# A change to a kernel

A Trainium2 kernel in Tile. Each change is traced through the code before it is run; then its result is given, and at the end why.

## The inputs

From the reference program:

~~~python
D_MODEL = 1024
BATCH = 1
SEQ = 512
DEPTH = 2
HEAD_DIM = 64
GROUP_HEADS = 4
GROUP_WIDTH = GROUP_HEADS * HEAD_DIM
N_GROUPS = 4
MIX_WIDTH = N_GROUPS * GROUP_WIDTH
BLOCK = 128
NEG_INF = -1e30
FOX_H = GROUP_HEADS
FOX_BIAS_INIT = 3.0
MLA_H = GROUP_HEADS
MLA_Q_RANK = D_MODEL // 4
MLA_KV_RANK = D_MODEL // 8
MLA_NOPE = HEAD_DIM
MLA_ROPE = HEAD_DIM // 2
MLA_V = HEAD_DIM
ROPE_THETA = 10000.0
SB_H = GROUP_HEADS
SWA_H = GROUP_HEADS
SWA_KV_H = 2
WINDOW = 128
D_FF = ((8 * D_MODEL + 767) // 768) * 256
ALPHA = (2.0 * DEPTH) ** 0.25
BETA = (8.0 * DEPTH) ** -0.25
SPLIT_SIZES = (
    FOX_H * HEAD_DIM, FOX_H * HEAD_DIM, FOX_H * HEAD_DIM, FOX_H,
    MLA_Q_RANK, MLA_KV_RANK, MLA_ROPE,
    SB_H * HEAD_DIM, SB_H * HEAD_DIM, SB_H * HEAD_DIM,
    SWA_H * HEAD_DIM, SWA_KV_H * HEAD_DIM, SWA_KV_H * HEAD_DIM,
)
IN_WIDTH = sum(SPLIT_SIZES)
MIX_WIDTH_2 = D_MODEL
DA_WIDTH = MIX_WIDTH_2 // 2
SC_WIDTH = MIX_WIDTH_2 // 4
DA_HEAD_DIM = 64
Q_BLOCK = 128
def setup_inputs(seed=0):
    out = dict(first_inputs(seed))
    for name, value in second_inputs(seed + 1).items():
        if name != "x":
            out[name + "_2"] = value
    return out
def setup_inputs(seed=0):
    import zlib
    import numpy as np
    out = dict(_drawn_inputs(seed))
    spreads = {}
    factors = {'fox_b_f': 26.392,
     'mla_g_q': 8.0,
     'mla_g_kv': 4.183,
     'swa_sinks': 3.68,
     'mix_g': 2.832,
     'ffn1_norm_2': 4.28,
     'lam_k1_2': 5.857,
     'lam_k2_2': 8.0,
     'subln_gain_2': 20.45,
     'lru_conv_b_2': 13.626,
     'lru_ba_2': 170.939,
     'lru_bx_2': 64.0,
     'ffn2_norm_2': 6.345,
     'final_norm_2': 21.102,
     'mix_norm_2': 3.077,
     'lru_wa_2': 3.109}
    for name, (base, spread) in spreads.items():
        noise = np.random.default_rng([zlib.crc32(name.encode()), seed]).standard_normal(out[name].shape)
        drawn = base * np.exp(spread * noise) if base else spread * noise
        out[name] = __import__('jax').numpy.asarray(drawn.astype(out[name].dtype))
    for name, factor in factors.items():
        out[name] = (out[name] * factor).astype(out[name].dtype)
    return out
~~~

## The kernel

This version passes the check below. Parts that the changes do not touch are left out, as marked.

~~~python
import math
from contextlib import ExitStack
import numpy as np
import concourse.bass as bass
import concourse.tile as tile
from concourse import mybir
from concourse._compat import with_exitstack
F32 = mybir.dt.float32
F32R = mybir.dt.float32r
BF16 = mybir.dt.bfloat16
I32 = mybir.dt.int32
AF = mybir.ActivationFunctionType
ALU = mybir.AluOpType
AX = mybir.AxisListType
P = 128
S = 512
D = 1024
ND = D // P
NB = S // P
# ... lines 20 to 24 left out
HALF = S // 2
# ... lines 26 to 30 left out
def _constants():
# ... lines 32 to 44 left out
    cos, sin = np.cos(ang).T, np.sin(ang).T
# ... lines 46 to 69 left out
def model_kernel(ctx: ExitStack, tc: tile.TileContext, A: dict, out: bass.AP, n1=DEPTH, n2=DEPTH):
    nc = tc.nc
    V, T, SC, G = nc.vector, nc.tensor, nc.scalar, nc.gpsimd
    gp = ctx.enter_context(tc.tile_pool(name="gp", bufs=1))
    wp = ctx.enter_context(tc.tile_pool(name="wp", bufs=1))
    tp = ctx.enter_context(tc.tile_pool(name="tp", bufs=1))
    sp = ctx.enter_context(tc.tile_pool(name="sp", bufs=3))
    pp = ctx.enter_context(tc.tile_pool(name="pp", bufs=1, space=bass.MemoryType.PSUM))
    dp = ctx.enter_context(tc.tile_pool(name="dp", bufs=1, space=bass.MemoryType.DRAM))
    ctx.enter_context(tc.manual_schedule(engines={mybir.EngineType.PE}))
    banks = {"mm": [0, 1, 2, 3], "sc": [4, 5]}
    held = {}
    def in_turn(kind, name):
        i = next(i for i in banks[kind] if i not in held.values())
        banks[kind].remove(i)
        banks[kind].append(i)
# ... lines 86 to 92 stand in the diff
        for key in keys:
            del held[key]
    def mmt(name="mm"):
        return in_turn("mm", name)
    def sct(name="sc"):
        return in_turn("sc", name)
    def more_scores():
        assert not held and len(banks["mm"]) == 4
        banks["sc"] += banks["mm"][2:]
        del banks["mm"][2:]
    def more_sums(first):
        n = slice(0, 2) if first else slice(2, 4)
        banks["mm"] = banks["sc"][n] + banks["mm"]
        del banks["sc"][n]
    def ptt():
        return pp.tile([P, 512], F32, tag="pt", bufs=1, name="pt")
    def pvt(name="pv"):
        return pp.tile([P, 512], F32, tag="pv", bufs=1, name=name)
    def tmp(name="tmp"):
        return tp.tile([P, 512], F32, tag="tmp", bufs=6, name=name)
    pend = []
    def tick(us, run=False):
        for p in pend:
            p[0] -= us
        while run and pend and pend[0][0] <= 0:
            pend.pop(0)[1]()
# ... lines 119 to 124 stand in the diff
    gp.tile([P, 96], F32, name="lead")
    sp.tile([P, 40], F32, name="foot", bufs=1)
    X = gp.tile([P, ND, S], F32, name="X")
    XH = gp.tile([P, ND, S], F32R, name="XH")
    XL = gp.tile([P, ND, S], F32R, name="XL")
    SA = gp.tile([P, S], F32, name="SA")
    SQ = gp.tile([P, S], F32, name="SQ")
    BC = SA
    ident = gp.tile([P, P], F32, name="ident")
    nc.sync.dma_start(ident, A["c_ident"])
    def wchunk(w, r0, nkt, c0, ncol, split=True, parts=1, place=None):
        raw = wp.tile([P, 1056], F32, tag="raw", bufs=3, name="raw")
        rv = raw[:, :nkt * ncol].rearrange("p (k c) -> p k c", k=nkt)
        nc.sync.dma_start(rv, w[r0:r0 + nkt * P, c0:c0 + ncol].rearrange("(k p) c -> p k c", p=P))
        if not split:
            return rv
        hv, lv = place if place is not None else wsplit(nkt, ncol)
        if place is None:
            SC.copy(hv, rv)
        for i in range(0, nkt, nkt // parts):
            ks = slice(i, i + nkt // parts)
            if place is not None:
                SC.copy(hv[:, ks], rv[:, ks])
            V.tensor_sub(lv[:, ks], rv[:, ks], hv[:, ks].bitcast(F32))
        return hv, lv
# ... lines 150 to 154 left out
    def mm3(ps, wh, wl, xh, xl, start, stop, us):
        T.matmul(ps, wh, xh, start=start, stop=False)
        T.matmul(ps, wh, xl, start=False, stop=False)
        T.matmul(ps, wl, xh, start=False, stop=stop)
# ... lines 159 to 164 left out
    def split(hi, lo, src):
        SC.copy(hi, src)
        V.tensor_sub(lo, src, hi.bitcast(F32))
    def split_scaled(hi, lo, src, g):
        SC.activation(hi, src, AF.Copy, scale=g)
        V.scalar_tensor_tensor(lo, src, g, hi.bitcast(F32), op0=ALU.mult, op1=ALU.subtract)
    def rsqrt(ve, n, out=None):
        y = sp.tile([P, 8], F32, tag="ry", name="ry")
        sh = sp.tile([P, 8], I32, tag="rsh", name="rsh")
        q = sp.tile([P, 8], F32, tag="rq", name="rq")
        hv = sp.tile([P, 8], F32, tag="rhv", name="rhv")
        y, sh, q, hv = y[:, :n], sh[:, :n], q[:, :n], hv[:, :n]
        V.tensor_single_scalar(sh, ve.bitcast(I32), 1, op=ALU.arith_shift_right)
        V.tensor_scalar(y.bitcast(I32), sh, -1, 0x5F3759DF, op0=ALU.mult, op1=ALU.add)
        V.tensor_scalar(hv, ve, -0.5, None, op0=ALU.mult)
        for i in range(3):
            V.tensor_mul(q, y, y)
# ... lines 182 to 187 stand in the diff
    def const_col(v, i):
        c = cst[:, 32 * i:32 * i + 1]
        V.memset(c, v)
        return c
# ... lines 192 to 199 stand in the diff
        ps = pvt("wake")
        for i in range(11):
            T.matmul(ps, z[:, :P], z, start=True, stop=True)
    def turn_x(xin, hh):
        hs = slice(hh * HALF, (hh + 1) * HALF)
        xps = []
        for t in range(0, ND, 2):
            ps = (mmt("xT") if t < 4 else sct("xT")).rearrange("p (m s) -> p m s", m=2)
            for m in range(2):
                for b in range(2):
                    T.transpose(ps[:, m, b * P:(b + 1) * P],
                                xin[2 * hh + b][:, (t + m) * P:(t + m + 1) * P], ident)
            xps.append((t, ps))
        def parts(n, keep=True):
            for t, ps in xps[parts.done:parts.done + n]:
                SC.copy(XH[:, t:t + 2, hs], ps)
                V.tensor_sub(XL[:, t:t + 2, hs], ps, XH[:, t:t + 2, hs].bitcast(F32))
# ... lines 217 to 219 left out
        def copies():
            for t, ps in xps:
                SC.copy(X[:, t:t + 2, hs], ps)
# ... lines 223 to 226 left out
    for vi, vec in enumerate((VEC_A, VEC_B)):
# ... lines 228 to 232 left out
    def load_columns():
        for vi, vec in enumerate((VEC_A, VEC_B)):
            rows = sum(n for _, n in vec)
            vr = tp.tile([P, P], F32, tag="vr", bufs=2, name="vr")
            for name, n in vec:
                a = A[name]
# ... lines 239 to 242 left out
            def fn(vi=vi, vr=vr, rows=rows):
# ... lines 244 to 263 left out
    def rms_later(box, wait=4.8):
        def stats():
            st = pvt("st")
            tok_sums(st, 0, SQ, range(NB), mcol)
            ve = sp.tile([P, NB], F32, tag="ve", name="ve")
# ... lines 269 to 273 left out
            def bc():
                bp = ptt()
                for j in range(NB):
                    bcast(bp[:, j * P:(j + 1) * P], rt[:, j:j + 1])
                    tick(0.11)
                SC.copy(BC, bp)
            later(4.6, bc)
        later(wait, stats)
# ... lines 282 to 288 left out
    class Norm1:
# ... lines 290 to 294 left out
        def pair(self, q, ps):
            if q == 0:
                with tc.high_priority(offset=PRIO):
                    for t in range(2):
                        V.scalar_tensor_tensor(X[:, t], X[:, t], ALPHA, ps[t], op0=ALU.mult, op1=ALU.add)
                    V.tensor_add(SA, X[:, 0], X[:, 1])
                def stats():
                    st = pvt("st")
                    tok_sums(st, 0, SA, range(NB), qcol)
                    m0 = sp.tile([P, NB], F32, tag="m0", name="m0")
                    self.m0 = m0
                    def bc():
                        bp = sct()
                        for j in range(NB):
                            bcast(bp[:, j * P:(j + 1) * P], m0[:, j:j + 1])
                            tick(0.11)
                        with tc.high_priority(offset=PRIO):
                            for t in (2, 3, 0, 1, 4, 5, 6, 7):
                                if t < 2:
                                    V.tensor_sub(X[:, t], X[:, t], bp)
                                    self.square(t)
                                else:
                                    V.scalar_tensor_tensor(X[:, t], X[:, t], ALPHA, bp,
                                                           op0=ALU.mult, op1=ALU.subtract)
                                if t == 3 and self.then is not None:
                                    self.then()
                    with tc.high_priority(offset=PRIO):
                        V.tensor_copy(m0, st[:, :NB])
                    later(1.0, bc)
                later(2.0, stats)
# ... lines 325 to 330 left out
        def bank(self, hh, t0, bank):
            hs = slice(hh * HALF, (hh + 1) * HALF)
            bk = bank.rearrange("p (m s) -> p m s", m=2)
            with tc.high_priority(offset=PRIO):
                V.tensor_add(X[:, t0:t0 + 2, hs], X[:, t0:t0 + 2, hs], bk)
                s = tmp("sq").rearrange("p (m s) -> p m s", m=2)
                SC.activation(s, X[:, t0:t0 + 2, hs], AF.Square)
# ... lines 338 to 350 stand in the diff
                tok_sums(st, 2, SQ, (2 * hh, 2 * hh + 1), mcol)
                with tc.high_priority(offset=PRIO):
                    nm = sp.tile([P, 2], F32, tag="nmean", name="nmean")
                    V.scalar_tensor_tensor(nm, self.m0[:, 2 * hh:2 * hh + 2], 0.25, st[:, 0:2],
                                           op0=ALU.mult, op1=ALU.subtract)
                    ve = sp.tile([P, NB], F32, tag="ve", name="ve")
                    V.scalar_tensor_tensor(ve[:, :2], nm, -1.0, nm, op0=ALU.mult, op1=ALU.mult)
                    V.scalar_tensor_tensor(ve[:, :2], ve[:, :2], 1e-5, st[:, 2:4], op0=ALU.add, op1=ALU.add)
                    rn = sp.tile([P, 4], F32, tag="rn", name="rn")
                    rsqrt(ve[:, :2], 2, rn[:, 0:2])
                    V.tensor_mul(rn[:, 2:4], nm, rn[:, 0:2])
                def bc():
                    bp = sct()
                    for j in range(4):
                        bcast(bp[:, j * P:(j + 1) * P], rn[:, j:j + 1])
                        tick(0.11)
                    def tile_(t):
                        w = tmp("nw")[:, :HALF]
                        V.tensor_mul(w, X[:, t, hs], bp[:, :HALF])
                        V.tensor_add(w, w, bp[:, HALF:])
                        SC.activation(X[:, t, hs], w, AF.Identity, scale=self.g(t), bias=self.b(t))
                        if self.nxt is None:
                            SC.copy(XH[:, t, hs], X[:, t, hs])
                            G.tensor_sub(XL[:, t, hs], X[:, t, hs], XH[:, t, hs].bitcast(F32))
                        else:
                            split_scaled(XH[:, t, hs], XL[:, t, hs], X[:, t, hs], self.nxt(t))
                    for t in range(ND):
                        if self.pace and hh == 0:
                            later(0.75, lambda t=t: tile_(t), after=True)
                        else:
                            tile_(t)
                    if self.nxt is not None:
                        if hh == 0:
                            self.rest = squares
                        else:
                            later(0.0, squares)
                def squares():
                    for t in range(ND):
                        if t == 0:
                            SC.activation(SQ[:, hs], X[:, t, hs], AF.Square)
                        else:
# ... lines 392 to 399 stand in the diff
        for q in qs:
            pq = [mmt("o"), mmt("o")]
            for k0 in range(0, nkt, 4):
                n = min(4, nkt - k0)
                wh, wl = wchunk(w, k0 * P, n, q * 256, 256)
                for m in range(2):
                    c = slice(m * P, (m + 1) * P)
                    for k in range(n):
                        hi, lo = hview(k0 + k)
                        mm3(pq[m], wh[:, k, c], wl[:, k, c], hi, lo, k0 + k == 0, k0 + k == nkt - 1, MF)
            consume(q, pq)
    def out_halves(w, nkt, hview, consume, qs, bank=None, ahead=False):
        want = [(q, k0) for q in qs for k0 in range(0, nkt, 4)]
        got = {}
        if ahead:
            got = {(q, k0): wchunk(w, k0 * P, 4, q * 256, 256) for q, k0 in want}
            return lambda: halves(nkt, hview, consume, qs, bank, w, want, got)
        halves(nkt, hview, consume, qs, bank, w, want, got)
    def halves(nkt, hview, consume, qs, bank, w, want, got):
        for hh in range(2):
            hs = slice(hh * HALF, (hh + 1) * HALF)
            banks = {q: mmt("oh") for q in qs}
            order = want if hh == 0 else want[-4:] + want[:-4]
            if hh:
                got = {c: got[c] for c in want[-4:]}
            seen = {q: 0 for q in qs}
            for q, k0 in order:
                n = min(4, nkt - k0)
                if (q, k0) not in got:
                    got[q, k0] = wchunk(w, k0 * P, n, q * 256, 256)
                wh, wl = got[q, k0]
                for m in range(2):
                    c = slice(m * P, (m + 1) * P)
                    for k in range(n):
                        hi, lo = hview(k0 + k)
                        first = seen[q] == 0
                        seen[q] += 1
                        mm3(banks[q][:, m * HALF:(m + 1) * HALF], wh[:, k, c], wl[:, k, c], hi[:, hs], lo[:, hs],
                            first, seen[q] == 2 * nkt, MH)
                if bank is not None and seen[q] == 2 * nkt:
                    bank(hh, 2 * q, banks[q])
            flush()
            consume(hh, [(2 * q, banks[q]) for q in qs])
    def half_units(units, between=None):
        res = []
        for hh in range(2):
            if hh:
                flush()
                if between is not None:
                    between()
            hs = slice(hh * HALF, (hh + 1) * HALF)
            banks = [mmt("hg"), mmt("hg")]
            for k in range(ND):
                for u in range(2):
                    wh, wl = units[u][k // 4]
                    for m in range(2):
                        c = slice(m * P, (m + 1) * P)
                        mm3(banks[u][:, m * HALF:(m + 1) * HALF], wh[:, k % 4, c], wl[:, k % 4, c],
                            XH[:, k, hs], XL[:, k, hs], k == 0 and m == 0, k == ND - 1 and m == 1, MH)
            res.append(banks)
        return res
    def half_group(w0, c0, w1, c1):
        ch = []
        for k0 in (0, 4):
            ch.append((wchunk(w0, k0 * P, 4, c0, 256, parts=PARTS), wchunk(w1, k0 * P, 4, c1, 256, parts=PARTS)))
        return half_units(list(zip(*ch)))
    def g_unit(w, c0, evac, ncol=256, bank=mmt, ch=None, parts=1):
        if ch is None:
            ch = [wchunk(w, k0 * P, 4, c0, ncol, parts=parts) for k0 in (0, 4)]
        yield from g_chunks(ch, evac, ncol, bank)
    def g_chunks(ch, evac, ncol=256, bank=mmt):
        for m in range(ncol // P):
            ps = bank("u")
            hold("unit")
            c = slice(m * P, (m + 1) * P)
            for k in range(ND):
# ... lines 476 to 481 stand in the diff
    def g_unit_tok(w, c0, evac):
        ch = [wchunk(w, k0 * P, 4, c0, 256) for k0 in (0, 4)]
        for j in range(NB):
            ps = mmt("ut")[:, :256]
            hold("unit")
            js = slice(j * P, (j + 1) * P)
            for k in range(ND):
                wh, wl = ch[k // 4]
                T.matmul(ps, XH[:, k, js], wh[:, k % 4], start=(k == 0), stop=False)
                T.matmul(ps, XH[:, k, js], wl[:, k % 4], start=False, stop=False)
                T.matmul(ps, XL[:, k, js], wh[:, k % 4], start=False, stop=(k == ND - 1))
                tick(MH, True)
                if k == ND - 1:
                    let_go("unit")
# ... lines 496 to 500 left out
    class Fill:
        def __init__(self, gens):
            self.gens, self.done, self.last, self.credit = list(gens), 0, 1000, 0.0
        def pull(self, last=1000):
            while self.gens and self.done < last:
# ... lines 506 to 511 left out
        def fill(self, us):
            self.credit += us
            while self.credit > 0:
                c = self.pull(self.last)
# ... lines 516 to 522 left out
        def settle(self):
            while held:
                self.credit -= self.pull()
    def ffn(gate, up, down, box, first_half, tail, mid=None, res=None, ch=(None, None)):
        with tc.tile_pool(name="ffn", bufs=1) as fp:
# ... lines 528 to 546 left out
            for p in range(NPAIR):
                if p == 4 and mid is not None:
                    mid()
                if p == 0 and first_half:
                    if res is None:
                        res = half_group(gate, 0, up, 0)
                    if box is not None:
                        rms_later(box, 1.0)
                        drain(g_unit(gate, 256, lambda m, ps: gnext.append(ps), bank=sct))
                        flush()
                    for hh in range(2):
                        hs = slice(hh * HALF, (hh + 1) * HALF)
# ... lines 559 to 610 left out
    def layer1(l):
        w_in = A["w_in"][l]
        with tc.tile_pool(name="at1", bufs=1) as ap_:
            O = [ap_.tile([P, NB, 256], F32, tag=f"O{g}", name=f"O{g}") for g in range(4)]
# ... lines 615 to 620 left out
            fb = sp.tile([P, 4], F32, tag="fb", bufs=1, name="fb")
            G.dma_start(fb, A["fox_b_f"][l].partition_broadcast(P))
            fe = sp.tile([P, 4], F32, tag="fe", bufs=1, name="fe")
            G.dma_start(fe, A["c_gate"])
            G.dma_start(sink, A["swa_sinks"][l].partition_broadcast(P))
            def tables():
                nc.sync.dma_start(rope, A["c_rope"])
# ... lines 628 to 631 left out
                nc.sync.dma_start(sr.rearrange("p (h k) -> p h k", h=4), A["c_sel"])
                ar = [tmp("ar"), tmp("ar")]
                for hh in range(2):
                    nc.sync.dma_start(ar[hh].rearrange("p (h k) -> p h k", h=2), A["c_alibi"][:, 2 * hh:2 * hh + 2])
                V.tensor_mul(fb, fb, fe)
                V.tensor_reduce(bf, fb, axis=AX.X, op=ALU.add)
                V.tensor_scalar(nsink, sink, -1.0, None, op0=ALU.mult)
                V.tensor_copy(sel, sr.rearrange("p (h k) -> p h k", h=4))
                for hh in range(2):
                    V.tensor_copy(alibi[:, 2 * hh:2 * hh + 2], ar[hh].rearrange("p (h k) -> p h k", h=2))
            xin = [O[j].rearrange("p i c -> p (i c)") for j in range(NB)]
# ... lines 643 to 650 stand in the diff
                splits = turn_x(xin, 0)
            def gate(ap):
                return ap[:, :, 192:256].rearrange("p k (r h) -> p k r h", h=4)
            cut = ((slice(0, 160), slice(260, 420)), (slice(160, 176), slice(404, 420)),
# ... lines 655 to 666 stand in the diff
                ks = slice(k0 % 4, k0 % 4 + 2)
# ... lines 668 to 673 stand in the diff
                    SC.copy(hi[:, :, dst], rf[:, :, src])
                SC.copy(gate(hi), gsrc)
                for dst, src in cut:
                    V.tensor_sub(lo[:, :, dst], rf[:, :, src], hi[:, :, dst].bitcast(F32))
                V.tensor_sub(gate(lo), gsrc, gate(hi).bitcast(F32))
                if l == 0 and k0 == 4:
                    splits.copies()
            if l == 0:
                def second_half():
                    splits = turn_x(xin, 1)
                    splits(4, False)
                later(4.0, second_half)
# ... lines 686 to 688 left out
            for hh in range(2):
                hs = slice(hh * HALF, (hh + 1) * HALF)
                bm = res[hh][1]
                SC.copy(lat[2][:, hs], bm[:, :HALF])
                V.tensor_copy(mz[:, hs], bm[:, HALF:])
                for m in range(2):
                    SC.copy(lat[m][:, hs], res[hh][0][:, m * HALF:(m + 1) * HALF])
# ... lines 696 to 699 left out
            def lat_norm():
                s0, s1, s2 = tmp("s0"), tmp("s1"), tmp("s2")
                SC.activation(s2, lat[2], AF.Square)
                SC.activation(s0, lat[0], AF.Square)
                SC.activation(s1, lat[1], AF.Square)
                V.tensor_add(s0, s0, s1)
                def stats():
                    st = pvt("st")
                    tok_sums(st, 0, s2, range(NB), kcol)
                    tok_sums(st, NB, s0, range(NB), qcol)
# ... lines 710 to 716 stand in the diff
                            bcast(bp[:, j * P:(j + 1) * P], r[:, c0 + j:c0 + j + 1])
                            tick(0.11)
                        with tc.high_priority(offset=PRIO):
                            for i in tiles:
# ... lines 721 to 728 stand in the diff
            def forget():
                rt1 = tmp("rt1")
                V.tensor_mul(rope[0:32], mz[0:32], rope[0:32])
                V.tensor_mul(rt1[0:32], mz[32:64], rope[32:64])
                V.tensor_add(rope[0:32], rope[0:32], rt1[0:32])
                e, one = tmp("e"), tmp("one")
                hp = slice(64, 128)
# ... lines 736 to 741 left out
                V.tensor_tensor_scan(mz[hp], one[hp], e[hp], 0.0, ALU.mult, ALU.subtract)
# ... lines 743 to 770 left out
            def g_mla_w():
# ... lines 772 to 775 left out
                for dst, src in ((slice(0, 96), slice(0, 96)), (slice(96, 112), slice(80, 96)),
                                 (slice(112, 128), slice(64, 80))):
                    SC.copy(uh[:, :, dst], rv[:, :, src])
                    V.tensor_sub(ul[:, :, dst], rv[:, :, src], uh[:, :, dst].bitcast(F32))
                kvhl = ap_.tile([P, 2, 512], F32R, tag="m2", name="kvhl")
                kvr = wchunk(A["mla_w_ukv"][l], 0, 1, 0, 512, split=False)
                split(kvhl[:, 0], kvhl[:, 1], kvr[:, 0])
# ... lines 783 to 788 left out
                for j in range(NB):
                    js = slice(j * P, (j + 1) * P)
                    ps = mmt("mv")[:, :256].rearrange("p (h d) -> p h d", h=4)
                    T.matmul(ps, LH[:, 2, js], kvh[:, :, 64:128], start=True, stop=False)
                    T.matmul(ps, LH[:, 2, js], kvl[:, :, 64:128], start=False, stop=False)
                    T.matmul(ps, LL[:, 2, js], kvh[:, :, 64:128], start=False, stop=True)
# ... lines 795 to 797 left out
            def g_mla_qk(h):
# ... lines 799 to 801 left out
                ps = mmt("uq")
# ... lines 803 to 810 left out
                pk = mmt("uk")
                mm3(pk[0:64], kvh[:, h, 0:64], kvl[:, h, 0:64], LH[:, 2], LL[:, 2], True, True, MF)
                V.tensor_copy(KH[0:64], pk[0:64])
                SC.copy(KH[64:96], rope[0:32])
                mla[h] = (QH, KH)
                yield MF
            wd = {}
            def wq_evac(m, ps):
                if m == 0:
                    wd["qk"] = ap_.tile([P, 4, S], F32, tag="qk", name="wqk")
# ... lines 821 to 826 stand in the diff
                else:
                    vt = tmp("vt")
                    SC.copy(vt, ps)
                    def fn():
                        vp = ptt()
                        for j in range(NB):
                            T.transpose(vp[:, j * P:(j + 1) * P], vt[:, j * P:(j + 1) * P], ident)
# ... lines 834 to 836 left out
                    later(1.0, fn)
            def norm_group(g):
                ss = sp.tile([P, NB], F32, tag="ss", name="ss")
# ... lines 840 to 842 left out
                ve = sp.tile([P, NB], F32, tag="ve", name="ve")
                V.tensor_scalar(ve, ss, 1.0 / 256, 1e-6, op0=ALU.mult, op1=ALU.add)
                r = rsqrt(ve, NB)
                for i in range(NB):
                    V.tensor_scalar(O[g][:, i], O[g][:, i], r[:, i:i + 1], None, op0=ALU.mult)
            def turn_group(g, c):
                ps = (mmt if g else sct)("tg")
                for i in range(NB):
                    T.transpose(ps[:, i * P:(i + 1) * P], O[g][:, i, c * P:(c + 1) * P], ident)
# ... lines 852 to 854 left out
            w_o = A["w_o"][l]
            def xview(k):
                return XH[:, k], XL[:, k]
            def g_wo(q, ks, start, stop):
                for k in ks:
                    if (q, k // 4) not in wo:
                        wo[q, k // 4] = wchunk(w_o, (k // 4) * 512, 4, q * 256, 256)
                    wh, wl = wo[q, k // 4]
                    for m in range(2):
                        if start and k == ks[0]:
                            wo["ps", 2 * q + m] = mmt("o")
                            hold(2 * q + m)
                        c = slice(m * P, (m + 1) * P)
# ... lines 868 to 893 left out
            def soft_step(h, i, scores, kb, vfn, extra, hd, pr, b, Og, use_sink):
                def make():
# ... lines 896 to 911 left out
                    if i == NB - 1:
                        def fin():
# ... lines 914 to 969 left out
            for u in range(2):
                hds, pr = [{}, {}], {}
                for i in range(NB):
                    for b in range(2):
                        h = 2 * u + b
                        kb = [i] if i == 0 else [i - 1, i]
                        def extra(s, c, j, last, u=u):
                            T.matmul(s, identb, alibi[:, 2 * u + c, 256 - min(j + 1, 2) * P:], start=False, stop=last)
# ... lines 978 to 990 left out
            for u in range(2):
                hds, pr = [{}, {}], {}
                for i in range(NB):
                    for b in range(2):
                        h, nk = 2 * u + b, (i + 1) * P
                        def extra(s, c, j, last, u=u):
                            nk = (j + 1) * P
                            T.matmul(s, sel[:, 2 * u + c], CR[:, :nk], start=False, stop=False)
                            tick(max(0.11, nk / 2400))
                            cmask(s, j, "c_causal", last)
# ... lines 1001 to 1010 left out
                            None, hds[b], pr, b, O[0], False)))
            gw = g_mla_w()
            next(gw)
            drain(g_unit(w_in, 1956, wq_evac, parts=PARTS))
            wkv = g_unit(w_in, 2212, wkv_evac, parts=PARTS)
            for _ in range(8):
# ... lines 1017 to 1022 stand in the diff
            fill = Fill([g_mla_qk(1), wkv, g_mla_qk(2), g_mla_qk(3),
                         g_unit(w_in, 1188, sq_evac), g_unit(w_in, 1444, sk_evac), g_unit_tok(w_in, 1700, sv_evac),
                         g_unit(w_in, 0, fq_evac), g_unit(w_in, 256, fk_evac),
                         g_unit_tok(w_in, 512, fv_evac)])
            limits = {0: 2, 4: 3, 8: 4, 12: 7, 32: 10, 48: 1000}
            quotas = {0: 1.5, 32: 1.75, 48: 0.9, 52: 0.35, 57: 0.5}
# ... lines 1029 to 1045 left out
            def quota(s):
                fill.last = limits.get(s, fill.last)
                quo[0] = quotas.get(s, quo[0])
                for fn in at.get(s, ()):
                    fn()
                return quo[0]
            pre = [[], []]
            def ffn_chunk(i, u):
# ... lines 1054 to 1060 left out
                pre[u].append(wchunk((A["w_gate"], A["w_up"])[u][l], 512 * i, 4, 0, 256, parts=4,
                                     place=[x.rearrange("p (k c) -> p k c", c=256) for x in t]))
            for j, iu in enumerate(((0, 0), (0, 1), (1, 0), (1, 1))):
# ... lines 1064 to 1077 left out
            last = out_halves(w_o, ND, xview, ln.half, (2, 3), ln.bank, ahead=True)
# ... lines 1079 to 1097 left out
    def setup2():
# ... lines 1099 to 1118 left out
        SC.activation(e, e, AF.Exp, scale=-1.0)
        V.tensor_scalar(s, e, 2.0, None, op0=ALU.add)
# ... lines 1121 to 1124 left out
        for n in (13, 11, 9, 7, 5, 3, 1):
            V.tensor_mul(p, p, s2)
            V.tensor_scalar(p, p, 1.0 / n, None, op0=ALU.add)
        V.tensor_mul(p, p, s)
        V.tensor_scalar(e, lam, -1.0, 0.0, op0=ALU.mult, op1=ALU.max)
        V.scalar_tensor_tensor(p, p, 2.0, e, op0=ALU.mult, op1=ALU.add)
        V.tensor_scalar(nsp[:, :4], p, -8.0, None, op0=ALU.mult)
        rb = sp.tile([32, 8], F32, tag="rb", bufs=1, name="rb")
        G.dma_start(rb, A["rel_bias_2"])
        oh = tmp("oh")
        G.dma_start(oh[:32, :384], A["c_oh"])
        tm = tmp("tm")
        G.dma_start(tm[:8, :384], A["c_t5m"])
        def fn():
            ps = pvt()
            T.matmul(ps[:8, :384], rb, oh[:32, :384], start=True, stop=True)
            V.tensor_add(tm[:8, :384], tm[:8, :384], ps[:8, :384])
            G.dma_start(wt5, tm[:8, :384])
        later(30.0, fn)
    def layer2(l):
        w_in = A["w_in_2"][l]
        box = {}
        def res_pair(nxt, scale):
            def f(q, ps):
                for m in range(2):
                    t = 2 * q + m
                    V.scalar_tensor_tensor(X[:, t], ps[m], scale, X[:, t], op0=ALU.mult, op1=ALU.add)
# ... lines 1152 to 1159 left out
            return f
        def final_tail(down, nkt, hview):
            def gain(ts, hs):
                for t in ts:
                    SC.activation(X[:, t, hs], X[:, t, hs], AF.Copy, scale=col("final_norm_2", t))
            def turn(ps, j, t0):
                for t in range(4):
# ... lines 1167 to 1172 stand in the diff
                bank = banks[0][1].rearrange("p (m s) -> p m s", m=2)
                s = tmp("sq").rearrange("p (m s) -> p m s", m=2)
                for m in range(2):
                    V.scalar_tensor_tensor(X[:, 6 + m, hs], bank[:, m], 0.5, X[:, 6 + m, hs],
# ... lines 1177 to 1192 stand in the diff
                        o = [tmp("fo"), tmp("fo")]
                        V.tensor_scalar(o[0], got[j, 0], r[:, a:a + 1], None, op0=ALU.mult)
                        SC.activation(o[1], got[j, 1], AF.Copy, scale=r[:, a:a + 1])
# ... lines 1196 to 1204 stand in the diff
            ffn_tail(lambda t: col("mix_norm_2", 8 * l + t)))
        with tc.tile_pool(name="at2", bufs=1) as ap_:
            YH = ap_.tile([P, ND, S], F32R, name="YH")
            YL = ap_.tile([P, ND, S], F32R, name="YL")
            anti = ap_.tile([P, P], F32R, name="anti")
            ar = tmp("ar")
            G.dma_start(ar[:, :P], A["c_anti"])
# ... lines 1212 to 1216 left out
            drain(g_unit(w_in, 0, lambda m, ps: keep.append(ps)))
            flush()
            rt = box["rt"]
            def q_evac(u):
                def f(m, ps):
                    V.scalar_tensor_tensor(q[:, 2 * u + m], ps, 0.125, BC, op0=ALU.mult, op1=ALU.mult)
# ... lines 1223 to 1227 left out
            drain(g_unit(w_in, 256, q_evac(1)))
            xr, gel = {}, {}
            def lx_evac(m, ps):
# ... lines 1231 to 1237 left out
                for kk in range(3):
                    V.scalar_tensor_tensor(y, xp[:, kk:kk + S], cw(kk), y, op0=ALU.mult, op1=ALU.add)
# ... lines 1240 to 1253 left out
            drain(g_unit(w_in, 2304, lx_evac))
            drain(g_unit(w_in, 2560, lg_evac))
            drain(g_unit(w_in, 512, k_evac(0)))
# ... lines 1257 to 1292 left out
            drain(g_unit(w_in, 768, k_evac(1)))
            for u in range(2):
                drain(g_unit_tok(w_in, 1024 + 256 * u,
# ... lines 1296 to 1319 left out
            def bias(h):
                traw = tmp("traw").rearrange("p (a c) -> p a c", a=2)
                src = bass.AP(tensor=wt5.tensor, offset=wt5.offset + 2 * h * 384,
# ... lines 1323 to 1328 left out
            def da_step(h, i, a, hd):
                def make():
# ... lines 1331 to 1338 left out
                    if a == 0 and i in (0, 2):
# ... lines 1340 to 1351 left out
                        for g in groups:
                            for j in g:
                                w = (j + 1) * P
                                n = min(w, 256)
                                for b in range(2):
                                    for t in range(2):
                                        T.matmul(hd["s", j, b][:, w - n:], anti, T5[h][t][:, b, 256 - n:],
# ... lines 1359 to 1370 left out
                    c = sp.tile([P, 1], F32, tag="cc", name="cc")
                    with tc.high_priority(offset=AFTER):
                        V.reciprocal(c, rs[:, 1, i:i + 1])
                        V.scalar_tensor_tensor(c, c, lamc[:, l:l + 1], rs[:, 0, i:i + 1], op0=ALU.mult, op1=ALU.mult)
                        V.scalar_tensor_tensor(p0[:, :nk], pa[:, :nk], c, p0[:, :nk], op0=ALU.mult, op1=ALU.subtract)
                    st.pr, st.kb, st.fin = p0, list(range(i + 1)), None
                    st.vfn = lambda j: v[:, j, h * P:(h + 1) * P]
                    def pv_out():
                        if "pv" not in hd:
                            hd["pv"] = pvt()
                        return hd["pv"][:, i * P:(i + 1) * P]
                    st.pv_out = pv_out
                    if i == NB - 1:
                        def fin():
                            ri = sp.tile([P, NB], F32, tag="ri", name="ri")
                            V.reciprocal(ri, rs[:, 0])
                            o = tmp("o").rearrange("p (i d) -> p i d", i=NB)
                            V.scalar_tensor_tensor(o, hd["pv"].rearrange("p (i d) -> p i d", i=NB), -1.0,
                                                   ri.unsqueeze(2).to_broadcast([P, NB, P]),
                                                   op0=ALU.mult, op1=ALU.mult)
                            ss = sp.tile([P, NB], F32, tag="ss", name="ss")
                            for i_ in range(NB):
                                jk = tmp("jk")
                                SC.activation(jk[:, :P], o[:, i_], AF.Square, accum_out=ss[:, i_:i_ + 1])
                            ve = sp.tile([P, NB], F32, tag="ve", name="ve")
                            V.tensor_scalar(ve, ss, 1.0 / P, 1e-5, op0=ALU.mult, op1=ALU.add)
# ... lines 1397 to 1403 stand in the diff
                                split_scaled(YH[:, h], YL[:, h], ps, col("subln_gain_2", l))
                            later(10.0, fn)
                        st.fin = fin
                    return st
                return make
            fill = Fill([g_unit(w_in, 1792, sc_c_evac), g_unit(w_in, 2048, sc_x_evac),
                         g_unit(w_in, 1536, sc_b_evac)])
            wo = {}
            w_o = A["w_out_2"][l]
            def g_wo(ks, first, last, qs=(0, 1)):
                for kk in ks:
                    for q_ in qs:
                        if (q_, kk // 4) not in wo:
                            wo[q_, kk // 4] = wchunk(w_o, (kk // 4) * 512, 4, q_ * 256, 256)
                        wh, wl = wo[q_, kk // 4]
                        for m in range(2):
                            if first and kk == ks[0]:
                                wo["ps", 2 * q_ + m] = mmt("o")
                                hold(2 * q_ + m)
                            c = slice(m * P, (m + 1) * P)
                            mm3(wo["ps", 2 * q_ + m], wh[:, kk % 4, c], wl[:, kk % 4, c], YH[:, kk], YL[:, kk],
                                first and kk == ks[0], last and kk == ks[-1], MF)
# ... lines 1426 to 1475 left out
    if not n1:
        load_columns()
        with tc.tile_pool(name="xin", bufs=1) as xp_:
            xin = [xp_.tile([P, D], F32, name=f"xin{j}") for j in range(NB)]
# ... lines 1480 to 1527 left out
~~~

## The check

Each version is built for the chip and then run in the instruction-level simulator with its race detector on. The run must end, and the outputs must be finite and agree with the reference within bounds. A version can fail by a data race, a semaphore race, a deadlock, NaN or inf, wrong values, a read of memory that it has not written, or a refusal by the build. The simulator fills memory that was never written with NaN and refuses most reads of bytes that still belong to an earlier tile. Tile gives a tile its slot at its first write; tiles of one tag take their slots in the order in which the code first writes them, while other ready work may be reordered; a deadlock over slots is found when the kernel is built.

## Change 1, to the kernel above

~~~diff
--- before.py
+++ after.py
@@ -86,7 +86,7 @@
         t = pp.tile([P, 512], F32, tag=f"bank{i}", bufs=1, name=name)
         last[0] = i
         return t
-    last = [0]
+    last, unit = [0], [0]
     def hold(key):
         held[key] = last[0]
     def let_go(*keys):
@@ -119,6 +119,9 @@
     def later(us, fn, after=False):
         last = max([p[0] for p in pend], default=0.0)
         pend.append([last + us if after else max(us, last), fn])
+    def between(n, fn):
+        n = min(n, len(pend))
+        pend.insert(n, [pend[n - 1][0] if n else 0.0, fn])
     def flush():
         while pend:
             pend.pop(0)[1]()
@@ -182,6 +185,15 @@
             V.tensor_mul(q, q, hv)
             V.scalar_tensor_tensor(y if i < 2 or out is None else out, q, 1.5, y, op0=ALU.add, op1=ALU.mult)
         return y if out is None else out
+    def rsqrt_by_root(ve, n):
+        y = sp.tile([P, 8], F32, tag="ry", name="ry")[:, :n]
+        q = sp.tile([P, 8], F32, tag="rq", name="rq")[:, :n]
+        SC.activation(q, ve, AF.Sqrt)
+        V.reciprocal(y, q)
+        V.scalar_tensor_tensor(q, y, -0.5, ve, op0=ALU.mult, op1=ALU.mult)
+        V.tensor_mul(q, q, y)
+        V.scalar_tensor_tensor(y, q, 1.5, y, op0=ALU.add, op1=ALU.mult)
+        return y
     def bcast(dst, col):
         T.transpose(dst, col.to_broadcast([P, P]), ident)
     cst = gp.tile([P, 96], F32, name="cst")
@@ -192,8 +204,8 @@
     mcol = const_col(1.0 / D, 0)
     qcol = const_col(1.0 / 256, 1)
     kcol = const_col(1.0 / 128, 2)
-    def load_x(xin, j):
-        (nc.scalar if j in (0, 2) else nc.sync).dma_start(xin[j], A["x"][0, j * P:(j + 1) * P, :])
+    def load_x(xin, j, c0=0, n=D):
+        (nc.scalar if j in (0, 2) else nc.sync).dma_start(xin[j][:, c0:c0 + n], A["x"][0, j * P:(j + 1) * P, c0:c0 + n])
     def wake():
         z = tp.tile([P, 512], BF16, tag="tmp", bufs=6, name="zeros")
         V.memset(z, 0.0)
@@ -338,13 +350,18 @@
                 for m in range(2):
                     G.tensor_add(SA[:, hs], SA[:, hs], X[:, t0 + m, hs])
             self.sqs.append(s)
-        def half(self, hh, banks):
+            if self.pace and hh:
+                between(2 if len(self.sqs) == 2 else 1, lambda: self.add_squares(hh))
+        def add_squares(self, hh):
             hs = slice(hh * HALF, (hh + 1) * HALF)
             for s in self.sqs:
                 for m in range(2):
                     with tc.high_priority(offset=PRIO):
                         V.tensor_add(SQ[:, hs], SQ[:, hs], s[:, m])
             self.sqs = []
+        def half(self, hh, banks):
+            hs = slice(hh * HALF, (hh + 1) * HALF)
+            self.add_squares(hh)
             def stats():
                 st = pvt("st")
                 tok_sums(st, 0, SA, (2 * hh, 2 * hh + 1), mcol)
@@ -392,8 +409,8 @@
                             s = tmp("sq")[:, :HALF]
                             SC.activation(s, X[:, t, hs], AF.Square)
                             V.tensor_add(SQ[:, hs], SQ[:, hs], s)
-                later(3.8, bc)
-            later(5.6 if self.pace and hh else 3.6, stats)
+                later(4.0 if self.pace and hh else 3.8, bc)
+            later(4.2 if self.pace and hh else 3.6, stats)
             if hh and self.nxt is not None:
                 later(0.0, self.rest)
     def out_pairs(w, nkt, hview, consume, qs):
@@ -476,6 +493,7 @@
                 wh, wl = ch[k // 4]
                 mm3(ps, wh[:, k % 4, c], wl[:, k % 4, c], XH[:, k], XL[:, k], k == 0, k == ND - 1, MF)
                 if k == ND - 1:
+                    unit[0] = held["unit"]
                     let_go("unit")
                     evac(m, ps)
                 yield MF
@@ -643,8 +661,8 @@
             order = ExitStack()
             if l == 0:
                 order.enter_context(tc.manual_schedule(engines={mybir.EngineType.DVE, mybir.EngineType.Activation}))
-                load_x(xin, 0)
-                load_x(xin, 1)
+                for j in range(2):
+                    load_x(xin, j, 0, D // 2)
                 wake()
             chq, chm = [], []
             if l == 0:
@@ -655,12 +673,15 @@
                    (slice(176, 192), slice(388, 404)))
             for k0 in range(0, ND, 2):
                 rf = wchunk(w_in, k0 * P, 2, 768, 420, split=False)
+                if l == 0 and k0 == 0:
+                    for j in range(2):
+                        load_x(xin, j, D // 2, D // 2)
                 if l == 0 and k0 == 2:
                     load_x(xin, 2)
                 if l == 0 and k0 == 4:
                     load_x(xin, 3)
                 if l == 0 and k0 < 4:
-                    splits(2)
+                    splits(1)
                 if k0 % 4 == 0:
                     chq.append(wsplit(4, 256))
                     chm.append(wsplit(4, 256))
@@ -668,6 +689,8 @@
                 hi, lo = [t[:, ks] for t in chq[-1]]
                 SC.copy(hi, rf[:, :, 4:260])
                 V.tensor_sub(lo, rf[:, :, 4:260], hi.bitcast(F32))
+                if l == 0 and k0 < 4:
+                    splits(1)
                 hi, lo = [t[:, ks] for t in chm[-1]]
                 gsrc = rf[:, :, 0:4].unsqueeze(2).to_broadcast([P, 2, 16, 4])
                 for dst, src in cut:
@@ -710,7 +733,7 @@
                     ve = sp.tile([P, 2 * NB], F32, tag="ve2", name="ve2")
                     with tc.high_priority(offset=PRIO):
                         V.tensor_scalar(ve, st[:, :2 * NB], 1e-6, None, op0=ALU.add)
-                        r = rsqrt(ve, 2 * NB)
+                        r = rsqrt_by_root(ve, 2 * NB)
                     def bc(tiles, c0):
                         bp = sct()
                         for j in range(NB):
@@ -721,8 +744,8 @@
                                 gcol = col("mla_g_q", 2 * l + i) if i < 2 else col("mla_g_kv", l)
                                 V.scalar_tensor_tensor(lat[i], lat[i], gcol, bp, op0=ALU.mult, op1=ALU.mult)
                                 split(LH[:, i], LL[:, i], lat[i])
-                    later(5.2, lambda: bc((2,), 0))
-                    later(5.9, lambda: bc((0, 1), NB))
+                    later(5.6, lambda: bc((2,), 0))
+                    later(6.3, lambda: bc((0, 1), NB))
                 later(5.5, stats)
             lat_norm()
             CR = ap_.tile([P, S], F32R, name="CR")
@@ -821,6 +844,7 @@
                 SC.activation(wd["qk"][:, m], ps, AF.Copy, scale=0.125)
             def wkv_evac(m, ps):
                 if m == 0:
+                    held["kv"] = unit[0]
                     for kv in range(2):
                         SC.copy(wd["qk"][0:64, 2 + kv], ps[64 * kv:64 * kv + 64])
                         V.tensor_copy(wd["qk"][64:128, 2 + kv], ps[64 * kv:64 * kv + 64])
@@ -1017,6 +1041,7 @@
                 next(wkv)
             flush()
             drain(gw)
+            let_go("kv")
             drain(g_mla_qk(0))
             for _ in range(4):
                 next(wkv)
@@ -1167,6 +1192,13 @@
                     T.transpose(ps[:, t * P:(t + 1) * P], X[:, t0 + t, j * P:(j + 1) * P], ident)
                     tick(0.215)
                 return ps
+            def ahead(hh):
+                js = (2 * hh, 2 * hh + 1)
+                got = {(j, 0): turn(sct("fin"), j, 0) for j in js}
+                st = pvt("st")
+                for a, j in enumerate(js):
+                    T.matmul(st[:, a:a + 1], SQ[:, j * P:(j + 1) * P], mcol, start=(a == 0), stop=False)
+                ahead.of = got, st
             def consume(hh, banks):
                 hs = slice(hh * HALF, (hh + 1) * HALF)
                 js = (2 * hh, 2 * hh + 1)
@@ -1177,16 +1209,16 @@
                                            op0=ALU.mult, op1=ALU.add)
                     SC.activation(s[:, m], X[:, 6 + m, hs], AF.Square)
                 gain((6, 7), hs)
-                got = {(j, 0): turn(sct("fin"), j, 0) for j in js}
+                if hh == 0:
+                    ahead(hh)
+                got, st = ahead.of
                 def stats():
-                    st = pvt("st")
-                    for a, j in enumerate(js):
-                        for i, src in enumerate((SQ[:, j * P:(j + 1) * P], s[:, 0, a * P:(a + 1) * P],
-                                                 s[:, 1, a * P:(a + 1) * P])):
-                            T.matmul(st[:, a:a + 1], src, mcol, start=(i == 0), stop=(i == 2))
+                    for m in range(2):
+                        for a in range(2):
+                            T.matmul(st[:, a:a + 1], s[:, m, a * P:(a + 1) * P], mcol, start=False, stop=(m + a == 2))
                     ve = sp.tile([P, NB], F32, tag="ve", name="ve")
                     V.tensor_scalar(ve[:, :2], st[:, :2], 1e-6, None, op0=ALU.add)
-                    r = rsqrt(ve[:, :2], 2)
+                    r = rsqrt_by_root(ve[:, :2], 2)
                     got[js[0], 1] = turn(ptt(), js[0], 4)
                     got[js[1], 1] = turn(mmt("fin"), js[1], 4)
                     for a, j in enumerate(js):
@@ -1196,9 +1228,13 @@
                         for h2 in range(2):
                             (nc.scalar if a and h2 else nc.sync).dma_start(
                                 out[0, j * P:(j + 1) * P, 512 * h2:512 * (h2 + 1)], o[h2])
+                    if hh == 0:
+                        later(6.0, lambda: ahead(1))
                 later(2.2, stats)
             out_pairs(down, nkt, hview, res_pair(None, 0.5), range(3))
             gain(range(6), slice(0, S))
+            root = sp.tile([P, 8], F32, tag="rhv", name="root")
+            SC.activation(root[:, :1], mcol, AF.Sqrt)
             out_halves(down, nkt, hview, consume, (3,))
             flush()
         ffn(A["ffn1_gate_2"][l], A["ffn1_up_2"][l], A["ffn1_down_2"][l], box, l == 0 and n1 > 0,
@@ -1397,7 +1433,7 @@
                             r = rsqrt(ve, NB)
                             V.tensor_tensor(o, o, r.unsqueeze(2).to_broadcast([P, NB, P]), ALU.mult)
                             def fn():
-                                ps = ptt()
+                                ps = ptt() if h else mmt()
                                 for i_ in range(NB):
                                     T.transpose(ps[:, i_ * P:(i_ + 1) * P], o[:, i_], ident)
                                     tick(0.11)
~~~

### Trace

1. The hunks in order:
- `last, unit = [0], [0]`: a Python cell for a bank number.
- `between(n, fn)`: inserts a callback into `pend`.
- `rsqrt_by_root`: tags `ry`, `rq`; ACT Sqrt, then four DVE operations.
- `load_x` gains `c0, n`, a column range.
- `Norm1.bank`/`half`: `add_squares` into `SQ[:, hs]`, and new delays.
- `g_chunks`: records `held["unit"]`.
- layer1 loads: `load_x` of xin[0], xin[1] is split into columns 0:512 and 512:1024; `splits(2)` becomes two `splits(1)`.
- `lat_norm`: new rsqrt, later `bc`.
- `wkv_evac`: `held["kv"]`, released after `drain(gw)`.
- `final_tail`: `ahead(hh)` with banks from `sct` and `pv`, split accumulation, and an early Sqrt on `root`.
- layer2 `fn`: `ptt() if h else mmt()`.

2. `between`. In layer1, halves use qs=(2,3) and nkt=8, so the hh=1 order is (2,0),(2,4),(3,0),(3,4). `bank(1,4)` leaves one entry in `sqs` and inserts at index 1. `bank(1,6)` finds one or two entries. With `pend` empty, n=0 and the time is 0.0. Can an entry be added twice? `self.sqs = []` ends each `add_squares`, so a second callback adds no entry twice, and `half` picks up any remainder. `half(0)` emptied the list before hh=1, so no first-half square lands in the second half. The parameter `between` of `half_units` shadows the name only there. It closes.

3. `rsqrt_by_root`. q = sqrt(ve), y = 1/q, q = -0.5·y·ve, q = q·y, y = (q+1.5)·y: one Newton step on 1/sqrt(ve). For n=8, `ry` and `rq` are [P,8], wide enough. Sqrt runs on ACT and reciprocal on DVE, which is where the Trainium skill, "ScalarE: Activation LUTs", places them. In `lat_norm` the result feeds both `bc` calls, queued in the same order, and `flush()` runs them at the latest, before `drain(gw)`. It closes.

4. `held["kv"]`. `for _ in range(8): next(wkv)` runs k=0..7 of m=0. At k=7, `unit[0] = held["unit"]` precedes `let_go("unit")`, and `wkv_evac(0, ps)` then sets `held["kv"]`. Is the key there when `let_go("kv")` runs? Yes, the eighth `next` set it. One held bank out of four leaves three for gw. It closes.

5. `final_tail`. `ahead(0)` writes `st[:,0]` with start True, clearing the bank's bits, then `st[:,1]` with start False, which overwrites since its bit is clear (the Trainium skill, "PSUM — Partial Sum Buffer"). `stats` adds s[:,0] and s[:,1] to both columns with start False. Each column gets one SQ term and two s terms, as before. `ahead(1)` is queued at the end of `stats(0)`, and `flush()` before `consume(1)` runs it at the latest then, so `ahead.of` holds the new pair. The old `got` banks are read by the output scaling issued earlier in `stats(0)`. `gain(range(6), slice(0, S))` precedes both turns, and those turns read tiles 0..3. `root` is a [P,8] slot that nobody reads. It closes.

6. The `mmt()` for h=0 in layer2: `in_turn` skips held banks. Whether all mm banks could be held there depends on lines left out, so nothing is claimed from it.

7. The split of `load_x`. The order of the code at l=0 is:
- `for j in range(2): load_x(xin, j, 0, D // 2)`, which writes columns 0:512 of xin[0] and xin[1];
- `wake()`, then `chq, chm = [], []`;
- `if l == 0:` `splits = turn_x(xin, 0)`;
- `gate`, `cut`, then `for k0 in range(0, ND, 2)`;
- inside it, at k0 == 0 after `wchunk`, `load_x(xin, j, D // 2, D // 2)`, which writes columns 512:1024.
Does `turn_x` postpone its reads until `splits(...)` is called? Its loop `for t in range(0, ND, 2)` issues `T.transpose(..., xin[2 * hh + b][:, (t + m) * P:(t + m + 1) * P], ident)` directly in its body. Only the copies from PSUM are put off.

8. The trips of that loop for hh=0:
- t=0: m=0,1 read columns 0:256 of xin[0] and xin[1], already written by the first loads.
- t=2: columns 256:512, written.
- t=4: columns 512:768. No earlier statement writes them. The only writer is the DMA that the code issues later, at k0 == 0.
- t=6: columns 768:1024, the same.
Eight of the sixteen 128×128 transposes therefore read bytes without a writer.

9. Could dependency tracking put the DMA first? It records accesses in the order they are traced. The transpose is traced first, so the later DMA becomes a write after a read and is held until the transpose has finished. PE is also under manual order. Could something else have filled these bytes? `xin[j]` is a rearranged view of `O[j]`, a tile fresh from pool `at1` [P,4,256], and its later users are attention outputs. The left-out lines 615 to 620 lie in the unchanged kernel, where a whole-width `load_x` immediately before the turn was what supplied these columns; nothing printed shows another writer.

10. `splits(1)` twice at k0=0 and k0=2 gives four parts, t=0,2,4,6, matching the former 2+2. The counts hold, but parts 3 and 4 take banks turned from unwritten columns. XH and XL tiles 4..7 of the first half would carry NaN onward if the read itself were allowed.

11. Weighing: the read in step 8 stands on every schedule, since the program order itself puts the reader ahead of the writer, and it falls at the kernel's very start. It is not an unordered pair, because the later write waits for the read. NaN in the output would only follow from it. The callbacks, bank holds and split sums closed, apart from the unseen lines in step 6. The forecast is a read of never-written memory, at the transposes of columns 512:1024 of xin[0] and xin[1].

Verdict before the run: it reads memory that it has not written, or goes out of bounds (chance of passing: 3 in 100).

### Result

The version produced NaN or inf.

~~~text
NonfiniteError: xT_141 has 65536 nan elements, 100%
~~~

## Trying a fix

Step 8 found it: the 65536 nan elements of `xT_141` are 128 × 512, one whole bank filled by the `t=4` or `t=6` trip. The repair must trace `turn_x(xin, 0)` after both column loads; at `k0 == 0` that keeps the new DMA order.

~~~diff
--- before.py
+++ after.py
@@ -666,6 +666,4 @@
                 wake()
             chq, chm = [], []
-            if l == 0:
-                splits = turn_x(xin, 0)
             def gate(ap):
                 return ap[:, :, 192:256].rearrange("p k (r h) -> p k r h", h=4)
@@ -677,4 +675,5 @@
                     for j in range(2):
                         load_x(xin, j, D // 2, D // 2)
+                    splits = turn_x(xin, 0)
                 if l == 0 and k0 == 2:
                     load_x(xin, 2)
~~~

All 16 transposes now follow the loads of the columns they read, and `splits` exists before its first call. Between the old and new place the printed code traces only DMAs, so the order on PE and the turn of the banks stay. The second half's loads already precede `turn_x(xin, 1)`. The remaining risk is a later fault hidden by the NaN, in `ahead`, `between` or the held bank, which the trace found closed except for left-out lines. Chance of passing: 88 in 100.

The patched version passed the check.

The run confirms that columns 512:1024 of `xin[0]` and `xin[1]` need their loads traced before `turn_x(xin, 0)`; the patched version was not run on a chip. The patch cures the fault and gives up no part of the change. Moving the two column loads up before the old call would also serve, but ahead of the first weight chunk. The other hunks passed together; no run tested one alone.

## Why change 1 failed

The deciding rule comes from the simulator's stated behaviour: memory never written holds NaN, and here the check let the transposes' read of it through. The first load had already given each tile its slot, so the missing columns were unwritten bytes of a live tile. Before the change, whole-width loads ahead of the turn protected these lines. A chip would be harmed as well: the transposes would read whatever SBUF held and give wrong activations (not run).

The trace in hindsight. The cause was found, but the kind of failure was forecast wrongly. Steps 7 and 8 decided it.

Step 11 is false in "The forecast is a read of never-written memory" as the kind of failure that the check would report: the check let the read through and reported NaN in the transpose's own PSUM tile. Step 10's doubt, "if the read itself were allowed", is settled: it was.

Step 9 partly rested on left-out lines 615 to 620, and the message agrees with it. Step 6 stayed open on unseen lines; the patched version keeps that `mmt()` and passes. Step 4's "out of four" also assumes that unseen lines left the mm list at four.

To carry over. When one load is split into column ranges, check that every range is loaded in the code before the first instruction that reads it, and see whether a helper reads at its call or only in a deferred callback. Here the never-written part of a tile, read by a PE transpose, showed up as NaN in the transpose's own PSUM tile, not as a refused read.
